# A change to a kernel

A Trainium2 kernel in raw Bass. Each change is traced through the code before it is run; then its result is given, and at the end why.

## The inputs

From the reference program:

~~~python
D_MODEL = 1024
BATCH = 1
SEQ = 256
DEPTH = 2
MLA_HEADS = 8
MLA_Q_LORA = 512
MLA_KV_LORA = 256
MLA_NOPE = 128
MLA_ROPE = 64
MLA_V = 128
ROPE_THETA = 10000.0
DIFF_HEADS = 8
DIFF_HEAD_DIM = 64
D_FF_DENSE = 2816
N_EXPERTS = 8
TOP_K = 2
D_FF_EXPERT = 3584
Q_BLOCK = 128
EPS = 1e-6
N_DENSE = (DEPTH + 1) // 2
N_MOE = DEPTH // 2
W_CQ = MLA_Q_LORA
W_CKV = MLA_KV_LORA
W_KR = MLA_ROPE
W_DQ = DIFF_HEADS * 2 * DIFF_HEAD_DIM
W_DK = DIFF_HEADS * 2 * DIFF_HEAD_DIM
W_DV = DIFF_HEADS * 2 * DIFF_HEAD_DIM
D_IN = W_CQ + W_CKV + W_KR + W_DQ + W_DK + W_DV
MLA_OUT = MLA_HEADS * MLA_V
DIFF_OUT = DIFF_HEADS * 2 * DIFF_HEAD_DIM
kernel_name = "hybrid_mla_diffattn_gated_moe_encoder"
~~~

The reference program's inputs, by name, type and shape:

~~~text
x: float32 [1, 256, 1024]
positions: int32 [1, 256]
attn_norm_g: float32 [2, 1024]
w_in: float32 [2, 1024, 3904]
w_gate: float32 [2, 1024, 2048]
mla_q_norm_g: float32 [2, 512]
mla_kv_norm_g: float32 [2, 256]
mla_w_uq: float32 [2, 512, 1536]
mla_w_ukv: float32 [2, 256, 2048]
mla_qn_nope_g: float32 [2, 128]
mla_qn_rope_g: float32 [2, 64]
mla_kn_nope_g: float32 [2, 128]
mla_kn_rope_g: float32 [2, 64]
diff_qn_g: float32 [2, 64]
diff_kn_g: float32 [2, 64]
diff_lam_q1: float32 [2, 64]
diff_lam_k1: float32 [2, 64]
diff_lam_q2: float32 [2, 64]
diff_lam_k2: float32 [2, 64]
diff_subln_g: float32 [2, 128]
w_branch_a: float32 [2, 1024, 1024]
w_branch_b: float32 [2, 1024, 1024]
w_out: float32 [2, 1024, 1024]
ffn_norm_g: float32 [2, 1024]
dense_w_gate: float32 [1, 1024, 2816]
dense_w_up: float32 [1, 1024, 2816]
dense_w_down: float32 [1, 2816, 1024]
moe_w_router: float32 [1, 1024, 8]
moe_w_gate: float32 [1, 8, 1024, 3584]
moe_w_up: float32 [1, 8, 1024, 3584]
moe_w_down: float32 [1, 8, 3584, 1024]
~~~

## The kernel

This version passes the check below. Parts that the changes do not touch are left out, as marked.

~~~python
from contextlib import ExitStack
import numpy as np
import concourse.bass as bass
from concourse import mybir
F32 = mybir.dt.float32
F32R = mybir.dt.float32r
I32 = mybir.dt.int32
ALU = mybir.AluOpType
ACT = mybir.ActivationFunctionType
AX = mybir.AxisListType
P = 128
T = 256
# ... lines 13 to 19 left out
ROPE = 64
# ... lines 21 to 25 left out
EXP_CHUNKS = 3584 // 512
# ... lines 27 to 48 left out
BANKS = ("proj0", "proj1", "stat", "score0", "score1", "trans", "ctx", "val")
PHASES = []
for _l in range(DEPTH):
    PHASES += [
        (("norm", _l, 0), 1, dict(stat=1, sq=2, rs=1, h=DB)),
        (("latent", _l), 1, dict(proj0=2, proj1=2, stat=3, val=1, sq=4, rs=3, lat=3, kr=1, s4=1, s5=1)),
        (("pair", _l), PAIRS, dict(proj0=4, proj1=3, stat=5, score0=3, score1=3, trans=4, ctx=4, val=3,
# ... lines 56 to 61 left out
    if _l % 2 == 0:
        PHASES += [
            (("dense0", _l), 1, dict(proj0=1, proj1=1, silu=1, hid=1, s0=1)),
            (("dense", _l), DENSE_CHUNKS // 2, dict(proj0=2, proj1=2, score0=2, score1=2, trans=2, ctx=2,
                                                    silu=2, hid=2, x=8, s0=1, s1=1, s2=1, s3=1)),
            (("dense1", _l), 1, dict(score0=1, score1=1, trans=1, ctx=1, x=4, s1=1)),
        ]
    else:
        PHASES += [
            (("route", _l), 1, dict(val=2, trans=2, ctx=2, score0=2, score1=2, htok=4, xtok=4)),
# ... lines 72 to 82 left out
MOE_PAIR = dict(proj0=14, proj1=14, trans=14, score0=2, score1=2, ctx=6, val=6, stat=2, hi=84, split=84, used=84,
# ... lines 84 to 93 left out
def slot_count(slot, k, rnd, pair, j=0):
    v = MOE_START.get(f"s{slot}", 0) + k
# ... lines 96 to 98 left out
def step_items(t):
# ... lines 100 to 104 left out
    if t == EXP_CHUNKS:
        return [down, gate, up]
    if t == 2 * EXP_CHUNKS:
# ... lines 108 to 111 left out
def build(nc, x_t, pos_row, pos_col, const, gains, lam_vecs, w_lat, w_heads, w_dqk, w_dv, w_gates, w_merge,
          w_gu, w_dn, w_router, w_exp, out):
    with ExitStack() as ctx:
# ... lines 115 to 118 left out
        slots = [sb(f"slot{s}", [SLOT]) for s in range(6)]
# ... lines 120 to 172 left out
        full = {b: sem(f"{b}_full") for b in BANKS}
        free = {b: sem(f"{b}_free") for b in BANKS}
        slot_full = [sem(f"slot{s}_full") for s in range(6)]
        slot_free = [sem(f"slot{s}_free") for s in range(6)]
# ... lines 177 to 209 left out
        xtok_ready = sem("xtok_ready")
        rounds_ready = sem("rounds_ready")
        gather_ready = sem("gather_ready")
        hi_ready = sem("hi_ready")
        split_ready = sem("split_ready")
        split_free = sem("split_free")
        he_hi_ready = sem("he_hi_ready")
        he_ready = sem("he_ready")
        hidT_hi_ready = sem("hidT_hi_ready")
        hidT_ready = sem("hidT_ready")
        scatter_ready = sem("scatter_ready")
        y_ready = sem("y_ready")
        comb_done = sem("comb_done")
        out_ready = sem("out_ready")
        out_sent = sem("out_sent")
        def c_(name):
            a, b = CONST[name]
            return cst[:, a:b]
        def g_(l, name, j=0):
            a = GAIN[name][0] + j
            return gn[:, l, a:a + 1]
        def blk(ap, b, n=P):
            return ap[:, b * n:(b + 1) * n]
        block = ctx.enter_context(nc.Block())
        @block.sync
        def _(sp):
            sp.dma_start(xT[:], x_t).then_inc(x_in, 16)
            for dst, src in ((cst[:], const), (gn[:], gains), (lamv[:], lam_vecs), (posr[:], pos_row),
                             (posc[:], pos_col)):
                sp.dma_start(dst, src).then_inc(const_in, 16)
            def load(slot, before, src, width=SLOT):
                sp.wait_ge(slot_free[slot], before + 1)
                sp.dma_start(slots[slot][:, 0:width], src).then_inc(slot_full[slot], 16)
            def one(arr, i):
                return arr[bass.ds(i, 1)].rearrange("a p n -> p (a n)")
            for l in range(DEPTH):
                load(4, count(("latent", l), "s4", 0), w_lat[l, :, 0:4096])
                load(5, count(("latent", l), "s5", 0), w_lat[l, :, 4096:4096 + 3072], 3072)
                with sp.Fori(0, PAIRS) as i:
                    for s, arr in enumerate((w_heads, w_dqk, w_dv, w_gates)):
                        load(s, count(("pair", l), f"s{s}", 0, i), one(arr, i + l * PAIRS), arr.shape[2])
                for s, piece in ((4, 0), (5, 1), (0, 2), (1, 3), (2, 4), (3, 5)):
                    load(s, count(("merge", l), f"s{s}", 0), w_merge[l, piece])
                if l % 2 == 0:
                    load(0, count(("dense0", l), "s0", 0), w_gu[0])
                    load(1, count(("dense", l), "s1", 0), w_dn[0], 2048)
                    with sp.Fori(0, DENSE_CHUNKS // 2) as i:
                        load(2, count(("dense", l), "s2", 0, i), one(w_gu, i * 2 + 1))
                        load(3, count(("dense", l), "s3", 0, i), one(w_dn, i * 2 + 1), 2048)
                        load(0, count(("dense", l), "s0", 0, i), one(w_gu, i * 2 + 2))
                        load(1, count(("dense", l), "s1", 1, i), one(w_dn, i * 2 + 2), 2048)
            sp.wait_ge(x_ready, count(("merge", 1), "x", 4))
            sp.dma_start(wr, w_router).then_inc(router_in, 16)
            def experts(rnd):
                with sp.Fori(0, EXPERTS // 2) as pair:
                    def step(t, j=0):
                        for kind, chunk, slot, used in step_items(t):
                            at = chunk * 3 + ("gate", "up", "down").index(kind)
                            idx = pair * (2 * EXP_CHUNKS * 3)
                            idx = idx + at if isinstance(j, int) else idx + j * 6 + at
                            load(slot, slot_count(slot, used, rnd, pair, j), one(w_exp, idx))
                    step(0)
                    for t0 in (1, EXP_CHUNKS + 1):
                        with sp.Fori(0, EXP_CHUNKS // 2) as j:
                            step(t0, j)
                            step(t0 + 1, j)
                        step(t0 + EXP_CHUNKS - 1)
            experts(0)
            sp.wait_ge(rounds_ready, 1)
            n = sp.value_load(nrnd[0:1, 0:1], min_val=1, max_val=MAX_ROUNDS)
            with sp.If(n > 1):
                with sp.Fori(1, n) as rnd:
                    experts(rnd)
            sp.wait_ge(out_ready, 1)
            sp.dma_start(out.rearrange("(t p) d -> p t d", p=P), acc).then_inc(out_sent, 16)
            sp.wait_ge(out_sent, 16)
        @block.tensor
        def _(pe):
            def take(bank, n):
                pe.wait_ge(free[bank], n + 1)
# ... lines 290 to 297 stand in the diff
                for k in range(DB):
                    if k % 4 == 0:
                        pe.wait_ge(sq_ready, count(ph, "sq", k // 4 + 1))
                    m = mm(o[:, 0:T], c_("ones"), merged[:, k], k, DB)
                m.then_inc(full["stat"], 1)
            def latent(l):
                ph = ("latent", l)
                need(4, count(ph, "s4", 0))
                for job in range(2):
                    o = take(f"proj{job}", count(ph, f"proj{job}", 0))
                    for b in range(2):
                        for k in range(DB):
                            if job == 0 and b == 0:
                                pe.wait_ge(h_ready, count(("norm", l, 0), "h", k + 1))
# ... lines 312 to 318 stand in the diff
                    for b in range(2 - job):
                        for k in range(DB):
# ... lines 321 to 327 stand in the diff
                    o = take("stat", count(ph, "stat", s))
                    for k, b in enumerate(blocks):
                        m = mm(o[:, 0:T], c_(ones), gates[:, b], k, len(blocks))
                    m.then_inc(full["stat"], 1)
                pe.wait_ge(lat_ready, count(ph, "lat", 3))
                o = take("val", count(ph, "val", 0))
                mm(o[:, 0:T], c_("rot"), gates[:, 14], 0, 1).then_inc(full["val"], 1)
            def pair(l, i):
                ph = ("pair", l)
                def cn(name, k):
                    return count(ph, name, k, i)
                def stat(g):
                    pe.wait_ge(sq_ready, cn("sq", g + 1))
                    o = take("stat", cn("stat", g))
                    w = T if g == 2 else 2 * T
                    mm(o[:, 0:w], c_("ones" if g < 2 else "half_ones"), sqp[:, g % 2, 0:w], 0, 1)\
                        .then_inc(full["stat"], 1)
                heads = slots[0][:, 0:2560]
                uq = heads[:, 0:1536].rearrange("p (k c) -> p k c", k=QLB)
                ukv = heads[:, 1536:2560].rearrange("p (k c) -> p k c", k=KLB)
                need(0, cn("s0", 0))
                pe.wait_ge(lat_ready, count(("latent", l), "lat", 2))
                o = take("proj0", cn("proj0", 0))
                for h in range(2):
                    for k in range(QLB):
                        m = mm(o[:, h * T:(h + 1) * T], blk(uq[:, k], h), latN[:, k], k, QLB)
                m.then_inc(full["proj0"], 1)
                o = take("proj1", cn("proj1", 0))
                for h in range(2):
                    for k in range(KLB):
                        m = mm(o[:, h * T:(h + 1) * T], blk(ukv[:, k], h), latN[:, QLB + k], k, KLB)
                m.then_inc(full["proj1"], 1)
                o = take("proj0", cn("proj0", 1))
                for k in range(QLB):
                    m = mm(o[:, 0:T], blk(uq[:, k], 2), latN[:, k], k, QLB)
                m.then_inc(full["proj0"], 1)
                o = take("val", cn("val", 0))
                for t in range(TT):
                    for k in range(KLB):
# ... lines 367 to 373 stand in the diff
                for m_, bank, job in ((0, "proj1", 1), (1, "proj0", 2)):
                    o = take(bank, cn(bank, job))
                    for h in range(2):
                        for k in range(DB):
# ... lines 378 to 384 stand in the diff
                for t in range(TT):
# ... lines 386 to 392 stand in the diff
                mm(o[:, 0:T], c_("rot"), qk[:, 2, 0:T], 0, 1).then_inc(full["val"], 1)
                stat(4)
                gw = slots[3][:].rearrange("p (k c) -> p k c", k=DB)
                def gate(bank, job, b0):
                    o = take(bank, cn(bank, job))
                    for b in range(2):
                        for k in range(DB):
                            m = mm(o[:, b * T:(b + 1) * T], blk(gw[:, k], b0 + b), hT[:, k], k, DB)
                    m.then_inc(full[bank], 1)
                pe.wait_ge(qk_ready, cn("qk", 5))
                pe.wait_ge(kr_ready, count(("latent", l), "kr", 1))
                for h in range(2):
                    o = take(f"score{h}", cn(f"score{h}", 0))
                    for q in range(TT):
                        mm(o[:, q * T:(q + 1) * T], qk[:, 0, h * T + q * P:h * T + (q + 1) * P],
                           qk[:, 1, h * T:(h + 1) * T], 0, 2)
                        m = mm(o[:, q * T:(q + 1) * T], qk[64 * h:64 * h + 64, 2, T + q * P:T + (q + 1) * P],
                               krT[64 * h:64 * h + 64, :], 1, 2)
                    m.then_inc(full[f"score{h}"], 1)
                need(3, cn("s3", 0))
                gate("proj1", 2, 0)
                def diff_scores(h):
                    if h == 0:
                        pe.wait_ge(qk_ready, cn("qk", 6))
                    for c in range(2):
                        o = take(f"score{c}", cn(f"score{c}", 1 + h))
                        for q in range(TT):
                            r = slice(64 * c, 64 * c + 64)
                            m = mm(o[:, q * T:(q + 1) * T], qk[r, 3, h * T + q * P:h * T + (q + 1) * P],
                                   qk[r, 4, h * T:(h + 1) * T], 0, 1)
                        m.then_inc(full[f"score{c}"], 1)
                def turn(n, src, ready, value):
                    pe.wait_ge(ready, value)
                    o = take("trans", cn("trans", n))
                    for k in range(TT):
                        for q in range(TT):
                            m = nc.tensor.transpose(o[:, k * T + q * P:k * T + (q + 1) * P],
                                                    src[:, q, k * P:(k + 1) * P], c_("ident"))
                    m.then_inc(full["trans"], 1)
                def weigh(n, v, ready):
                    pe.wait_ge(v_ready, ready)
                    pe.wait_ge(probT_ready, cn("pt", n + 1))
                    o = take("ctx", cn("ctx", n))
                    for k in range(TT):
                        m = mm(o[:, 0:T], v[:, k], probT[:, n % 2, k], k, TT)
                    m.then_inc(full["ctx"], 1)
                diff_scores(0)
                for h in range(2):
                    turn(h, prob[:, h], mla_prob, cn("pn", h + 1))
                for h in range(2):
# ... lines 443 to 449 stand in the diff
                    weigh(2 + h, v_diff[:, :, h * P:(h + 1) * P], cn("v", 2))
            def merge(l):
                ph = ("merge", l)
                jobs = [0, 0]
                def product(slot, b0, src, bank):
                    w = slots[slot][:].rearrange("p (k c) -> p k c", k=DB)
                    o = take(f"proj{bank}", count(ph, f"proj{bank}", jobs[bank]))
                    jobs[bank] += 1
                    for b in range(2):
                        for k in range(DB):
                            m = mm(o[:, b * T:(b + 1) * T], blk(w[:, k], b0 + b), src[:, k], k, DB)
                    m.then_inc(full[f"proj{bank}"], 1)
                pe.wait_ge(free["ctx"], count(("pair", l), "ctx", 4, PAIRS - 1) + 1)
# ... lines 463 to 469 stand in the diff
                    mm(o[:], c_("ones"), merged[:, 2 * g:2 * g + 2].rearrange("p a b -> p (a b)"), 0, 1)\
                        .then_inc(full["stat"], 1)
                pe.wait_ge(ob_ready, count(ph, "ob", 4))
# ... lines 473 to 490 stand in the diff
                    need(slot, count(ph, f"s{slot}", kslot, i))
                    for m_ in range(2):
                        o = take(f"proj{m_}", count(ph, f"proj{m_}", job, i))
                        for b in range(2):
                            for k in range(DB):
                                if ph[0] == "dense0" and m_ == 0 and b == 0:
# ... lines 497 to 503 stand in the diff
                    need(slot, kslot)
                    pe.wait_ge(hid_ready, hid_n)
                    for q, bank in enumerate(("score0", "score1", "trans", "ctx")):
                        o = take(bank, count(ph, bank, job, i))
                        for b in range(2):
# ... lines 509 to 515 stand in the diff
                    gate_up(loop, i, 2, 0, 0)
                    down(loop, i, 1, count(loop, "s1", 0, i), 0, count(loop, "hid", 0, i), 0)
                    gate_up(loop, i, 0, 0, 1)
                    down(loop, i, 3, count(loop, "s3", 0, i), 1, count(loop, "hid", 1, i), 1)
                down(last, 0, 1, count(last, "s1", 0), 0, count(last, "x", 0) * 0 + START[last]["hid"], 0)
            def route(l):
                ph = ("route", l)
                pe.wait_ge(router_in, 16)
                o = take("val", count(ph, "val", 0))
                for t in range(TT):
                    for k in range(DB):
                        if t == 0:
                            pe.wait_ge(h_ready, count(("norm", l, 1), "h", k + 1))
                        m = mm(o[:, t * EXPERTS:(t + 1) * EXPERTS], hT[:, k, t * P:(t + 1) * P],
                               wr[:, k * EXPERTS:(k + 1) * EXPERTS], k, DB)
                m.then_inc(full["val"], 1)
                for src, banks in ((hT, ("trans", "ctx")), (xT, ("score0", "score1"))):
                    for t in range(TT):
                        for half, bank in enumerate(banks):
                            o = take(bank, count(ph, bank, t))
                            for k in range(4):
                                m = nc.tensor.transpose(o[:, k * P:(k + 1) * P],
                                                        src[:, half * 4 + k, t * P:(t + 1) * P], c_("ident"))
                            m.then_inc(full[bank], 1)
                pe.wait_ge(sel_ready, 1)
                o = take("val", count(ph, "val", 1))
                E = EXPERTS
                mm(o[:, 0:E], c_("before"), rt[:, 0, 0], 0, 1)
                mm(o[:, E:2 * E], c_("before"), rt[:, 0, 1], 0, 2)
                mm(o[:, E:2 * E], c_("ones"), rt[:, 0, 0], 1, 2)
                mm(o[:, 2 * E:3 * E], c_("ones"), rt[:, 0, 0], 0, 2)
                mm(o[:, 2 * E:3 * E], c_("ones"), rt[:, 0, 1], 1, 2).then_inc(full["val"], 1)
            def experts(rnd):
                with pe.Fori(0, EXPERTS // 2) as pair_:
                    def cn(name, k, j=0, per_j=0):
                        return moe_count(name, k, rnd, pair_, j, per_j)
                    def gather(par, half):
                        if half == 0:
                            pe.wait_ge(gather_ready, cn("g", par + 1))
                        bank = ("ctx", "val")[half]
                        o = take(bank, cn(bank, par))
                        for b in range(4):
                            for t in range(TT):
                                c = (half * 4 + b) * P
                                m = mm(o[:, b * CAP:(b + 1) * CAP], htok[:, t, c:c + P], G[par][:, t], t, TT)
                        m.then_inc(full[bank], 1)
                    def scatter_matrix(par):
# ... lines 563 to 568 stand in the diff
                        pe.wait_ge(y_ready, cn("y", par + 1))
                        for t in range(TT):
                            for half, bank in enumerate(("ctx", "val")):
                                o = take(bank, cn(bank, 2 + 2 * par + t))
# ... lines 573 to 579 stand in the diff
                        par = 0 if t < EXP_CHUNKS else 1
                        def granule(n):
                            n = n + granules_before(t)
                            pe.wait_ge(split_ready, cn("split", n + 1, j, 12))
                            return w_hi[n % RING][:], w_lo[n % RING][:]
                        def gate_up(m_, n0):
                            o = take(f"proj{m_}", cn(f"proj{m_}", t, j, 2))
                            if t in (0, EXP_CHUNKS) and m_ == 0:
                                pe.wait_ge(he_ready, cn("he", par + 1))
                            for half in range(2):
                                h, lo_ = granule(n0 + half)
                                for k in range(4):
# ... lines 592 to 605 stand in the diff
                            looped = not isinstance(j, int)
                            if c == 0 and not looped:
                                for b in range(2):
                                    take(f"score{b}", cn(f"score{b}", own))
                            pe.wait_ge(hidT_ready, cn("ht", t, j, 2))
                            for half in range(2):
                                h, lo_ = granule(n0 + half)
                                for k in range(2):
                                    f = half * 2 + k
                                    for b in range(2):
                                        m = exact(ps[f"score{b}"][:], hidT_hi[:, f], hidT_lo[:, f],
# ... lines 617 to 626 stand in the diff
                            scatter_matrix(0)
                            gate_up(0, 0)
                            gate_up(1, 2)
                        elif t == EXP_CHUNKS:
                            gather(1, 0)
                            turn()
                            gather(1, 1)
# ... lines 634 to 644 stand in the diff
                            turn()
                            gate_up(1, 2)
                            down(4)
                    step(0)
                    for par, t0 in enumerate((1, EXP_CHUNKS + 1)):
                        step(t0)
                        step(t0 + 1)
                        with pe.Fori(1, EXP_CHUNKS // 2) as j:
                            step(t0, j)
                            step(t0 + 1, j)
                        step(t0 + EXP_CHUNKS - 1)
            pe.wait_ge(const_in, 80)
            for l in range(DEPTH):
                norm(l, 0)
                latent(l)
                with pe.Fori(0, PAIRS) as i:
                    pair(l, i)
                merge(l)
                norm(l, 1)
                if l % 2 == 0:
                    dense(l)
                else:
                    route(l)
            experts(0)
            pe.wait_ge(rounds_ready, 1)
            n = pe.value_load(nrnd[0:1, 0:1], min_val=1, max_val=MAX_ROUNDS)
            with pe.If(n > 1):
                with pe.Fori(1, n) as rnd:
                    experts(rnd)
        @block.scalar
        def _(act):
            def fresh(bank, n):
                act.wait_ge(full[bank], n + 1)
                return ps[bank]
            A = nc.scalar.activation
            def rsqrt(bank_n, at, width, mean):
                o = fresh("stat", bank_n)
                h, c = at
                out_, ms = rsp[:, h, c:c + width], msp[:, h, c:c + width]
                A(ms, o[:, 0:width], ACT.Identity, bias=eps[:, 0:1], scale=mean)
                A(out_, o[:, 0:width], ACT.Ln, bias=eps[:, 0:1], scale=mean)
                act.drain().then_inc(free["stat"], 1)
                A(out_, out_, ACT.Exp, scale=-0.5).then_inc(rs_ready, 1)
            def norm(l, which, x_value):
                ph = ("norm", l, which)
                if x_value:
                    act.wait_ge(x_ready, x_value)
                for half in range(2):
                    A(merged[:, half * 4:half * 4 + 4], xT[:, half * 4:half * 4 + 4], ACT.Square)\
                        .then_inc(sq_ready, 1)
                rsqrt(count(ph, "stat", 0), (0, 0), T, 1.0 / D)
            def latent(l):
                ph = ("latent", l)
                for g, (bank, job, b0, nb) in enumerate((("proj0", 0, 0, 2), ("proj1", 0, 2, 2),
                                                         ("proj0", 1, 4, 2), ("proj1", 1, 6, 1))):
                    o = fresh(bank, count(ph, bank, job))[:, 0:nb * T].rearrange("p (b t) -> p b t", t=T)
                    A(gates[:, 8 + b0:8 + b0 + nb], o, ACT.Copy)
                    A(gates[:, b0:b0 + nb], o, ACT.Square).then_inc(sq_ready, 1)
                    act.drain().then_inc(free[bank], 1)
                for s, n in enumerate((4 * P, 2 * P, ROPE)):
                    if s == 0:
                        act.wait_ge(h_ready, count(("norm", l, 0), "h", DB))
                    rsqrt(count(ph, "stat", s), (s // 2, (s % 2) * T), T, 1.0 / n)
            def pair(l, i):
                ph = ("pair", l)
                def cn(name, k):
                    return count(ph, name, k, i)
                def take(g, bank, job):
                    o = fresh(bank, cn(bank, job))
                    w = T if g == 2 else 2 * T
                    A(qk[:, g, 0:w], o[:, 0:w], ACT.Copy)
                    if g >= 2:
                        act.wait_ge(full["stat"], cn("stat", g - 1))
                    A(sqp[:, g % 2, 0:w], o[:, 0:w], ACT.Square).then_inc(sq_ready, 1)
                    act.drain().then_inc(free[bank], 1)
                def factors(g):
                    w = T if g == 2 else 2 * T
                    if g >= 2:
                        act.wait_ge(qk_ready, cn("qk", (1, 2, 3)[g - 2]))
                    rsqrt(cn("stat", g), (g % 2, 0), w, 1.0 / (P if g < 2 else ROPE))
                take(0, "proj0", 0)
                take(1, "proj1", 0)
                factors(0)
                take(2, "proj0", 1)
                factors(1)
                take(3, "proj1", 1)
                factors(2)
                take(4, "proj0", 2)
                factors(3)
                factors(4)
                for h in range(2):
                    act.wait_ge(mla_max, cn("mx", h + 1))
                    o = fresh(f"score{h}", cn(f"score{h}", 0))
                    for q in range(TT):
                        m = A(prob[:, h, q], o[:, q * T:(q + 1) * T], ACT.Exp, bias=nmx[:, 2 * h + q:2 * h + q + 1],
                              scale=MLA_SCALE, accum_out=sums[:, 2 * h + q:2 * h + q + 1])
                    m.then_inc(mla_exp, 1)
                    act.drain().then_inc(free[f"score{h}"], 1)
                def turned(n):
                    o = fresh("trans", cn("trans", n))
                    if n >= 2:
                        act.wait_ge(full["ctx"], cn("ctx", n - 1))
                    A(probT[:, n % 2].rearrange("p a b -> p (a b)"), o[:], ACT.Copy).then_inc(probT_ready, 1)
                    act.drain().then_inc(free["trans"], 1)
                def diff_exps(h):
                    act.wait_ge(diff_max, cn("dmx", h + 1))
# ... lines 751 to 781 left out
            def route(l):
                ph = ("route", l)
                for name, banks, dst, ready in (("h", ("trans", "ctx"), htok, htok_ready),
                                                ("x", ("score0", "score1"), acc, xtok_ready)):
                    for t in range(TT):
                        for half, bank in enumerate(banks):
                            o = fresh(bank, count(ph, bank, t))
                            A(dst[:, t, half * 512:(half + 1) * 512], o[:], ACT.Copy).then_inc(ready, 1)
# ... lines 790 to 792 left out
            def experts(rnd):
                with act.Fori(0, EXPERTS // 2) as pair_:
                    def cn(name, k, j=0, per_j=0):
                        return moe_count(name, k, rnd, pair_, j, per_j)
                    def gathered(par):
                        for half, bank in enumerate(("ctx", "val")):
                            o = fresh(bank, cn(bank, par))
                            A(he_hi[par][:, half * 4:half * 4 + 4].rearrange("p a b -> p (a b)"), o[:], ACT.Copy)\
                                .then_inc(he_hi_ready, 1)
                    def scatter_matrix(par):
                        o = fresh("stat", cn("stat", par))
                        act.wait_ge(comb_done, cn("comb", par) + 1)
                        A(S[:], o[:, 0:T], ACT.Copy).then_inc(scatter_ready, 1)
                        act.drain().then_inc(free["stat"], 1)
                    def outputs(par):
                        if par:
                            act.wait_ge(comb_done, cn("comb", par) + 1)
                        for b in range(2):
                            o = fresh(f"score{b}", cn(f"score{b}", par))
# ... lines 812 to 814 left out
                            act.drain().then_inc(free[f"score{b}"], 1)
                    def step(t, j=0):
                        items = step_items(t)
                        def high(n):
                            kind, chunk, slot, used = items[n // 2]
                            if n % 2 == 0:
                                act.wait_ge(slot_full[slot], slot_count(slot, used, rnd, pair_, j) * 16 + 16)
                            g = granules_before(t) + n
                            act.wait_ge(split_free, cn("used", g + 1, j, 12))
                            A(w_hi[g % RING][:], slots[slot][:, n % 2 * GRAN:(n % 2 + 1) * GRAN], ACT.Copy)\
# ... lines 825 to 833 left out
                        if t == 0:
# ... lines 835 to 838 left out
                            scatter_matrix(0)
                            high(3)
                            silu_of_gate()
                        elif t == EXP_CHUNKS:
# ... lines 843 to 852 left out
                            scatter_matrix(1)
                        elif t == 2 * EXP_CHUNKS:
# ... lines 855 to 868 left out
                    for t0 in (1, EXP_CHUNKS + 1):
                        with act.Fori(0, EXP_CHUNKS // 2) as j:
                            step(t0, j)
                            step(t0 + 1, j)
                        step(t0 + EXP_CHUNKS - 1)
# ... lines 874 to 905 left out
        def _(dve):
            V = nc.vector
            def fresh(bank, n):
                dve.wait_ge(full[bank], n + 1)
# ... lines 910 to 914 left out
            def setup():
                V.memset(eps[:], EPS).then_inc(eps_set, 1)
                for n, s in enumerate(slot_free + list(free.values()) + [comb_done, scatter_ready] + [split_free] * RING):
# ... lines 918 to 956 left out
            def root(value, at, width):
                dve.wait_ge(rs_ready, value)
                h, c = at
                y, m_ = rsp[:, h, c:c + width], msp[:, h, c:c + width]
                V.scalar_tensor_tensor(m_, m_, -0.5, y, ALU.mult, ALU.mult)
                dve.drain()
                V.tensor_tensor(m_, m_, y, ALU.mult)
                dve.drain()
                V.scalar_tensor_tensor(y, m_, 1.5, y, ALU.add, ALU.mult)
# ... lines 966 to 987 left out
            def pair(l, i):
# ... lines 989 to 1013 left out
                for h in range(2):
                    o = fresh(f"score{h}", cn(f"score{h}", 0))
# ... lines 1016 to 1019 left out
                def diff_logits(h):
                    for c in range(2):
                        o = fresh(f"score{c}", cn(f"score{c}", 1 + h))
                        V.scalar_tensor_tensor(dprob[:, h, c].rearrange("p a b -> p (a b)"),
                                               dist[:].rearrange("p a b -> p (a b)"),
                                               cst[:, bass.ds(i * 2 + (CONST["slope"][0] + h), 1)], o[:],
                                               ALU.mult, ALU.add).then_inc(free[f"score{c}"], 1)
# ... lines 1027 to 1069 left out
            def merge(l):
                ph = ("merge", l)
                jobs = [0, 0]
                def job(bank):
                    o = fresh(f"proj{bank}", count(ph, f"proj{bank}", jobs[bank]))
# ... lines 1075 to 1083 left out
                for half in range(2):
                    for bank in range(2):
                        b = 4 * half + 2 * bank
                        V.tensor_tensor(two(merged, b), job(bank)[:], two(gates, b), ALU.mult)\
                            .then_inc(free[f"proj{bank}"], 1)
                    for bank in range(2):
                        b = 4 * half + 2 * bank
                        V.tensor_tensor(tmp[:].rearrange("p a b -> p (a b)"), job(bank)[:], two(gates, DB + b), ALU.mult)\
                            .then_inc(free[f"proj{bank}"], 1)
# ... lines 1093 to 1096 left out
                for half in range(2):
                    for bank in range(2):
                        b = 4 * half + 2 * bank
                        V.tensor_tensor(two(xT, b), two(xT, b), job(bank)[:], ALU.add).then_inc(x_ready, 1)
                        dve.drain().then_inc(free[f"proj{bank}"], 1)
            def dense(l):
# ... lines 1103 to 1107 left out
                def add(ph, job, i):
                    for q, bank in enumerate(("score0", "score1", "trans", "ctx")):
# ... lines 1110 to 1113 left out
                first, loop, last = ("dense0", l), ("dense", l), ("dense1", l)
                hidden(first, 0, 0, 0)
# ... lines 1116 to 1121 left out
            def route(l):
# ... lines 1123 to 1128 left out
                def best(src, m_, f_, onehot):
                    V.tensor_reduce(sc1[:, m_], src, AX.X, ALU.max)
                    dve.drain()
                    for t in range(TT):
                        V.scalar_tensor_tensor(sc[:, t], src[:, t], sc1[:, m_, t:t + 1], c_("first_wins"),
# ... lines 1134 to 1175 left out
            def experts(rnd):
                place, wt = rt[:, 7], rt[:, 6]
                with dve.Fori(0, EXPERTS // 2) as pair_:
# ... lines 1179 to 1188 left out
                    def gathered(par):
                        for half, bank in enumerate(("ctx", "val")):
                            dve.wait_ge(he_hi_ready, cn("hehi", 2 * par + half + 1))
                            h = he_hi[par][:, half * 4:half * 4 + 4].rearrange("p a b -> p (a b)")
                            m = V.tensor_tensor(he_lo[par][:, half * 4:half * 4 + 4].rearrange("p a b -> p (a b)"),
                                                ps[bank][:], h.bitcast(F32), ALU.subtract)
                            if half:
                                m.then_inc(he_ready, 1)
                            dve.drain().then_inc(free[bank], 1)
                    def combined(par):
                        for t in range(TT):
                            for half, bank in enumerate(("ctx", "val")):
                                o = fresh(bank, cn(bank, 2 + 2 * par + t))
                                a = acc[:, t, half * 512:(half + 1) * 512]
                                m = V.tensor_tensor(a, a, o[:], ALU.add)
                                if t and half:
                                    m.then_inc(comb_done, 1)
                                dve.drain().then_inc(free[bank], 1)
                    def step(t, j=0):
                        items = step_items(t)
                        def low(n):
                            kind, chunk, slot, used = items[n // 2]
                            g = granules_before(t) + n
                            dve.wait_ge(hi_ready, cn("hi", g + 1, j, 12))
                            V.tensor_tensor(w_lo[g % RING][:], slots[slot][:, n % 2 * GRAN:(n % 2 + 1) * GRAN],
                                            w_hi[g % RING][:].bitcast(F32), ALU.subtract).then_inc(split_ready, 1)
                            if n % 2:
                                dve.drain().then_inc(slot_free[slot], 1)
# ... lines 1217 to 1236 left out
                        elif t == EXP_CHUNKS:
# ... lines 1238 to 1247 left out
                        elif t == 2 * EXP_CHUNKS:
# ... lines 1249 to 1262 left out
                    for t0 in (1, EXP_CHUNKS + 1):
                        with dve.Fori(0, EXP_CHUNKS // 2) as j:
                            step(t0, j)
                            step(t0 + 1, j)
                        step(t0 + EXP_CHUNKS - 1)
# ... lines 1268 to 1288 left out
def constants():
# ... lines 1290 to 1303 left out
    half = ROPE // 2
    freq = np.float32(10000.0) ** (-np.arange(half, dtype=np.float32) / np.float32(half))
    put("inv_freq", freq[p % half][:, None])
    put("slope", -(2.0 ** -(np.arange(1, HEADS + 1))) * (1 / DIFF_SCALE))
    return c
def layout(a):
# ... lines 1310 to 1346 left out
    E, C = EXPERTS, EXP_CHUNKS
# ... lines 1348 to 1367 left out
~~~

## The check

Each version is built for the chip and then run in the instruction-level simulator with its race detector on. The run must end, and the outputs must be finite and agree with the reference within bounds. A version can fail by a data race, a semaphore race, a deadlock, NaN or inf, wrong values, a read of memory that it has not written, or a refusal by the build. The simulator fills memory that was never written with NaN and refuses most reads of bytes that still belong to an earlier tile.

## Change 1, to the kernel above

~~~diff
--- before.py
+++ after.py
@@ -290,8 +290,14 @@
                 return ps[bank]
             def need(slot, before):
                 pe.wait_ge(slot_full[slot], before * 16 + 16)
-            def mm(out_, lhsT, rhs, k, n, **kw):
-                return nc.tensor.matmul(out_, lhsT, rhs, start=(k == 0), stop=(k == n - 1), **kw)
+            owed = []
+            def release(sem_):
+                owed.append(sem_)
+            def mm(out_, lhsT, rhs, k, n):
+                m = nc.tensor.matmul(out_, lhsT, rhs, start=(k == 0), stop=(k == n - 1))
+                if owed and k < n - 1:
+                    m.then_inc(owed.pop(0), 1)
+                return m
             def norm(l, which):
                 ph = ("norm", l, which)
                 o = take("stat", count(ph, "stat", 0))
@@ -312,7 +318,7 @@
                             c = (k * 4 + job * 2 + b) * P
                             m = mm(o[:, b * T:(b + 1) * T], slots[4][:, c:c + P], hT[:, k], k, DB)
                     m.then_inc(full[f"proj{job}"], 1)
-                nc.tensor.drain().then_inc(slot_free[4], 1)
+                release(slot_free[4])
                 need(5, count(ph, "s5", 0))
                 for job in range(2):
                     o = take(f"proj{job}", count(ph, f"proj{job}", 1))
@@ -321,7 +327,7 @@
                             c = (k * 3 + job * 2 + b) * P
                             m = mm(o[:, b * T:(b + 1) * T], slots[5][:, c:c + P], hT[:, k], k, DB)
                     m.then_inc(full[f"proj{job}"], 1)
-                nc.tensor.drain().then_inc(slot_free[5], 1)
+                release(slot_free[5])
                 for s, (sq_n, ones, blocks) in enumerate(((2, "ones", range(0, 4)), (3, "ones", range(4, 6)),
                                                           (4, "half_ones", range(6, 7)))):
                     pe.wait_ge(sq_ready, count(ph, "sq", sq_n))
@@ -367,7 +373,7 @@
                         m = mm(o[:, t * T:(t + 1) * T], latN[:, QLB + k, t * P:(t + 1) * P],
                                ukv[:, k, 2 * P:4 * P], k, KLB)
                 m.then_inc(full["val"], 1)
-                nc.tensor.drain().then_inc(slot_free[0], 1)
+                release(slot_free[0])
                 stat(0)
                 dqk = slots[1][:].rearrange("p (m k c) -> p m k c", m=2, k=DB)
                 need(1, cn("s1", 0))
@@ -378,7 +384,7 @@
                             m = mm(o[:, h * T:(h + 1) * T], blk(dqk[:, m_, k], h), hT[:, k], k, DB)
                     m.then_inc(full[bank], 1)
                     stat(1 + m_)
-                nc.tensor.drain().then_inc(slot_free[1], 1)
+                release(slot_free[1])
                 dv = slots[2][:, 0:2048].rearrange("p (k c) -> p k c", k=DB)
                 need(2, cn("s2", 0))
                 o = take("val", cn("val", 1))
@@ -386,7 +392,7 @@
                     for k in range(DB):
                         m = mm(o[:, t * T:(t + 1) * T], hT[:, k, t * P:(t + 1) * P], dv[:, k], k, DB)
                 m.then_inc(full["val"], 1)
-                nc.tensor.drain().then_inc(slot_free[2], 1)
+                release(slot_free[2])
                 stat(3)
                 pe.wait_ge(qk_ready, cn("qk", 3))
                 o = take("val", cn("val", 2))
@@ -443,7 +449,7 @@
                     weigh(h, v_mla[:, :, h * P:(h + 1) * P], cn("v", 1))
                 diff_scores(1)
                 gate("proj0", 3, 2)
-                nc.tensor.drain().then_inc(slot_free[3], 1)
+                release(slot_free[3])
                 for h in range(2):
                     turn(2 + h, dprob[:, h, 0], diff_prob, cn("w", h + 1))
                 for h in range(2):
@@ -463,7 +469,7 @@
                 need(4, count(ph, "s4", 0))
                 product(4, 0, oaT, 0)
                 product(4, 2, oaT, 1)
-                nc.tensor.drain().then_inc(slot_free[4], 1)
+                release(slot_free[4])
                 pe.wait_ge(sq_ready, count(ph, "sq", 1))
                 for g in range(4):
                     o = take("stat", count(ph, "stat", g))
@@ -473,18 +479,18 @@
                 need(5, count(ph, "s5", 0))
                 product(5, 0, obT, 0)
                 product(5, 2, obT, 1)
-                nc.tensor.drain().then_inc(slot_free[5], 1)
+                release(slot_free[5])
                 for slot, src in ((0, oaT), (1, obT)):
                     need(slot, count(ph, f"s{slot}", 0))
                     product(slot, 0, src, 0)
                     product(slot, 2, src, 1)
-                    nc.tensor.drain().then_inc(slot_free[slot], 1)
+                    release(slot_free[slot])
                 pe.wait_ge(merged_ready, count(ph, "mg", 4))
                 for slot in (2, 3):
                     need(slot, count(ph, f"s{slot}", 0))
                     product(slot, 0, merged, 0)
                     product(slot, 2, merged, 1)
-                    nc.tensor.drain().then_inc(slot_free[slot], 1)
+                    release(slot_free[slot])
             def dense(l):
                 def gate_up(ph, i, slot, kslot, job):
                     w = slots[slot][:].rearrange("p (m k c) -> p m k c", m=2, k=DB)
@@ -497,7 +503,7 @@
                                     pe.wait_ge(h_ready, count(("norm", l, 1), "h", k + 1))
                                 m = mm(o[:, b * T:(b + 1) * T], blk(w[:, m_, k], b), hT[:, k], k, DB)
                         m.then_inc(full[f"proj{m_}"], 1)
-                    nc.tensor.drain().then_inc(slot_free[slot], 1)
+                    release(slot_free[slot])
                 def down(ph, i, slot, kslot, job, hid_n, parity):
                     w = slots[slot][:, 0:2048].rearrange("p (f c) -> p f c", f=2)
                     h = hid[parity][:, 0:2 * T].rearrange("p (f t) -> p f t", f=2)
@@ -509,7 +515,7 @@
                             for f in range(2):
                                 m = mm(o[:, b * T:(b + 1) * T], blk(w[:, f], 2 * q + b), h[:, f], f, 2)
                         m.then_inc(full[bank], 1)
-                    nc.tensor.drain().then_inc(slot_free[slot], 1)
+                    release(slot_free[slot])
                 first, loop, last = ("dense0", l), ("dense", l), ("dense1", l)
                 gate_up(first, 0, 0, 0, 0)
                 with pe.Fori(0, DENSE_CHUNKS // 2) as i:
@@ -563,6 +569,8 @@
                         o = take("stat", cn("stat", par))
                         for t in range(TT):
                             m = nc.tensor.transpose(o[:, t * P:(t + 1) * P], Gw[:, t], c_("ident"))
+                            if owed and t == 0:
+                                m.then_inc(owed.pop(0), 1)
                         m.then_inc(full["stat"], 1)
                     def combine(par):
                         pe.wait_ge(scatter_ready, cn("st", par + 1) + 1)
@@ -573,7 +581,9 @@
                                 mm(o[:], S[:, t * P:(t + 1) * P], yrow[:, half * 512:(half + 1) * 512], 0, 1)\
                                     .then_inc(full[bank], 1)
                     def exact(o, a_hi, a_lo, w_h, w_l, first, last):
-                        nc.tensor.matmul(o, a_hi, w_h, start=first, stop=False)
+                        m = nc.tensor.matmul(o, a_hi, w_h, start=first, stop=False)
+                        if owed:
+                            m.then_inc(owed.pop(0), 1)
                         nc.tensor.matmul(o, a_hi, w_l, start=False, stop=False)
                         return nc.tensor.matmul(o, a_lo, w_h, start=False, stop=last)
                     def step(t, j=0):
@@ -592,14 +602,18 @@
                                     kk = half * 4 + k
                                     m = exact(o[:], he_hi[par][:, kk], he_lo[par][:, kk], blk(h, k, 512),
                                               blk(lo_, k, 512), kk == 0, kk == DB - 1)
-                                m.then_inc(split_free, 1)
-                            nc.tensor.drain().then_inc(full[f"proj{m_}"], 1)
+                                if half == 0:
+                                    m.then_inc(split_free, 1)
+                            m.then_inc(full[f"proj{m_}"], 1)
+                            release(split_free)
                         def turn():
                             pe.wait_ge(hid_ready, cn("hid", t, j, 2))
                             o = take("trans", cn("trans", t - 1, j, 2))
                             for f in range(4):
                                 m = nc.tensor.transpose(o[:, f * CAP:(f + 1) * CAP], hid_e[:, f * P:(f + 1) * P],
                                                         c_("ident"))
+                                if owed and f < 3:
+                                    m.then_inc(owed.pop(0), 1)
                             m.then_inc(full["trans"], 1)
                         def down(n0):
                             own, c = divmod(t - 1, EXP_CHUNKS)
@@ -617,10 +631,12 @@
                                                   h[:, k * D + b * 512:k * D + (b + 1) * 512],
                                                   lo_[:, k * D + b * 512:k * D + (b + 1) * 512],
                                                   c == 0 and f == 0 and not looped, c == EXP_CHUNKS - 1 and f == 3)
-                                m.then_inc(split_free, 1)
-                            if c == EXP_CHUNKS - 1:
-                                nc.tensor.drain().then_inc(full["score0"], 1)
-                                nc.tensor.drain().then_inc(full["score1"], 1)
+                                        if c == EXP_CHUNKS - 1 and f == 3:
+                                            m.then_inc(full[f"score{b}"], 1)
+                                if half == 0 or c < EXP_CHUNKS - 1:
+                                    m.then_inc(split_free, 1)
+                                else:
+                                    release(split_free)
                         if t == 0:
                             gather(0, 0)
                             gather(0, 1)
@@ -634,11 +650,12 @@
                             down(0)
                             gate_up(0, 2)
                             gate_up(1, 4)
+                            scatter_matrix(1)
                             combine(0)
-                            scatter_matrix(1)
                         elif t == 2 * EXP_CHUNKS:
                             turn()
                             down(0)
+                            nc.tensor.drain().then_inc(owed.pop(0), 1)
                             combine(1)
                         else:
                             gate_up(0, 0)
~~~

### Trace

1. The hunks, in order.
   - `mm` gains a build-time list `owed`. `release(sem_)` appends to it, and the next `mm` with `k < n - 1` pops one entry as its increment. The `**kw` argument goes.
   - latent: the drains for `slot_free[4]` and `slot_free[5]` become releases.
   - pair: the same for slots 0, 1, 2 and 3.
   - merge: slots 4, 5, 0, 1, 2, 3.
   - dense: `gate_up` and `down` release `slot_free[slot]`.
   - experts: `scatter_matrix`, `exact` and `turn` may pop. In `gate_up`, `split_free` stays on the last matmul of half 0 and is owed for half 1, and `full[proj]` moves to the last matmul. `down` puts `full[score b]` on the final matmul of each bank.
   - t == EXP_CHUNKS: `scatter_matrix(1)` moves before `combine(0)`. t == 2*EXP_CHUNKS: one drain pops an entry.

2. Is an increment on a later matmul a valid release of an earlier matmul's weights? The Trainium skill (TensorE: Matmul & The Clock Gate) says MATMULs start and complete in program order, and only LDWEIGHTS is pulled ahead. The popping matmul completes after every matmul traced before it, and those have consumed their loaded weights. A pulled-ahead LDWEIGHTS belongs to a later matmul. The ordering idea holds, so what remains is whether each entry is popped once per execution.

3. Can one instruction get two increments? `mm` pops only for `k < n - 1`, while `full` goes on the matmul with `k == n - 1`. `scatter_matrix` pops at t == 0 and signals at t == 1. `turn` pops at f < 3 and signals at f == 3. `exact` pops on its first matmul and returns its third. No printed `mm` call passes a keyword, so dropping `**kw` breaks no call.

4. Latent, l = 0. `norm` starts with `owed` empty. `release(slot_free[4])` is followed by `need(5, ...)` and a matmul with k = 0, n = 8, which pops. Could slot 5's load need slot 4's release? SP issues `load(4)` and then `load(5)` before any later use of slot 4, so no. `release(slot_free[5])` is popped by the stat matmul k = 0 of 4. `owed` is empty after that, since the `rot` matmul has n = 1 and the list is already clear.

5. Pair, a `Fori` body traced once, entered with `owed` = [].
   - Slot 0: `stat(0)` is a (0, 1) matmul and pops nothing. The first `dqk` matmul pops it, after `need(1, ...)`. SP loads slot 1 of this trip before slot 0 of the next.
   - Slot 1: popped by the first `dv` matmul.
   - Slot 2: `stat(3)`, `rot` and `stat(4)` are (0, 1). The first score matmul, `0, 2`, pops it.
   - Slot 3: released after `gate("proj0", 3, 2)`. This phase's `turn` uses a plain transpose and pops nothing. The first matmul of `weigh(2, ...)`, k = 0 of TT = 2, pops it.

   Exit state is [], equal to entry state. Trips 0, 1 and 3 behave alike, with one increment per slot per trip.

6. Merge. Slot 4 is owed across four (0, 1) stat matmuls and popped by `product(5, 0, ...)`. Slot 5 is popped by slot 0's product, slot 0 by slot 1's, slot 1 by slot 2's, slot 2 by slot 3's. Slot 3 is left owed at the end and popped by `norm(l, 1)`, matmul k = 0 of 8. That norm waits for `sq_ready`, which follows from `x_ready` through the projection banks, not from slot 3's release. The list is empty at `dense`.

7. Dense, l = 0. D_FF_DENSE = 2816 with 256-wide chunks gives 11 chunks, and `DENSE_CHUNKS // 2` gives 5 trips. The question is whether the body's entry and exit lists agree.
   - Before the loop, `gate_up(first, 0, 0, 0, 0)` ends with `owed` = [slot_free[0]].
   - Body, `gate_up(loop, i, 2, 0, 0)`: its first matmul is given the `slot_free[0]` increment. Then [slot_free[2]].
   - `down(loop, i, 1, ...)`: matmul f = 0 of 2 gets `slot_free[2]`. Then [slot_free[1]].
   - `gate_up(loop, i, 0, 0, 1)`: first matmul gets `slot_free[1]`. Then [slot_free[0]].
   - `down(loop, i, 3, ...)`: first matmul gets `slot_free[0]`. Then [slot_free[3]].
   - After the loop, `down(last, 0, 1, ...)`: first matmul gets `slot_free[3]`. Then [slot_free[1]].

   Entry is [slot_free[0]] and exit is [slot_free[3]]. The body is traced once, so at run time each trip gives slot 0 two increments and slot 3 none. Slot 3's single increment lies after the loop.

8. Numbers for slot 3. `setup` visits every `slot_free` for an initial increment (its tail is left out, but `before + 1` in `load` assumes one). With 8 heads two per trip, pair uses slot 3 four times and merge once, so `slot_free[3]` reaches 1 + 4 + 1 = 6.
   - Trip 0: SP waits for before + 1 = 5 + 1 = 6 and loads. `slot_full[3]` becomes 96. PE's `down(..., 3, ...)` passes at 96. Its matmuls finish, and no increment on `slot_free[3]` follows.
   - Trip 1: SP loads slot 2, whose release came from trip 0's `down(1)`. It then reaches `load(3, count(("dense", l), "s3", 0, i), ...)`, which waits for 7. The value stays 6.
   - PE in trip 1 runs `gate_up` on slot 2, `down` on slot 1 and `gate_up` on slot 0, all from data SP loaded in trip 0. Then `need(3, ...)` waits for `slot_full[3]` >= 112 while the value is 96.

   The next increment of `slot_free[3]` is in `down(last, ...)`, after PE has left the loop. SP waits for PE and PE waits for SP.

9. Could the surplus on slot 0 cause a race first? In trip 0, SP's `load(0, ...)` waits for the pre-loop release, which trip 0's first matmul gives correctly. The first surplus increment is trip 1's first matmul. SP's next slot 0 wait follows `load(3)` of trip 1, where SP is already stuck. All increments of this semaphore between setup and the hang come from PE's in-order matmuls. No wait is met early before the hang.

10. The remaining places. In the experts, `split_free` is the owed kind carried between steps, and a list holding only that semaphore can cross a loop edge in balance. Moving `scatter_matrix(1)` before `combine(0)` writes only the stat bank. ACT's copy into `S` still waits for `comb_done`, and DVE's increment for that follows combine 0. So `S` is not overwritten early. These phases come after the dense loop and are not reached.

11. Weighing. The deferral is sound on the engine's ordering, and latent, pair and merge balance. The dense loop does not: its first matmul repeats the pre-loop slot 0 release, and slot 3's release is pushed past the loop. This is certain on every schedule and is met in the second trip of layer 0. The forecast is a deadlock between SP at `load(3)` and PE at `need(3)`.

Verdict before the run: it deadlocks (chance of passing: 2 in 100).

### Result

The version deadlocked.

~~~text
DeadlockException: Deadlock detected!
simulate(): machine quiescent with 5 timeline(s) still parked — deadlock:
  Core 0: SP waits for PE, PE waits for SP.
  The program has branches, so an instruction said to be still to come may never run.
  Core 0: SP is stuck at I-8075 (FusedRegOps, just before kernel.py:242): slot3_free (Sem125) is 6 and must be >= 7. PE I-1463 (Matmult, kernel.py:297) would add 1, but comes 56 instructions after I-1393, where PE is stuck; 8 more instructions would add to it.
  Core 0: PE is stuck at I-1393 (RegisterAlu, just before kernel.py:297): slot0_full (Sem116) is 112 and must be >= 128. SP I-139 (DMACopy, kernel.py:242) adds 16 on each pass of its loop, and SP is stuck in that loop at I-8075; 8 more instructions would add to it.
  Core 0: PL is stuck at I-8067 (EventSemaphore): barrier_Pool_Activation_PE_DVE_SP_gather (Sem96) is 0 and must be >= 4. SP I-8064 (Drain, just after kernel.py:284) would add 1, but comes 160 instructions after I-8075, where SP is stuck; 3 more instructions would add to it.
  Core 0: DVE is stuck at I-6632 (RegisterAlu, just before kernel.py:1123): proj1_full (Sem101) is 24 and must be >= 25. PE I-1356 (Matmult, kernel.py:297) adds 1 on each pass of its loop, and PE is stuck in that loop at I-1393; 32 more instructions would add to it.
  Core 0: ACT is stuck at I-4947 (RegisterAlu, just before kernel.py:793): proj0_full (Sem100) is 28 and must be >= 29. PE I-1337 (Matmult, kernel.py:297) adds 1 on each pass of its loop, and PE is stuck in that loop at I-1393; 33 more instructions would add to it.
~~~

## Trying a fix

Step 7 found this list imbalance. SP at I-8075 is step 8's slot 3 wait, 6 against 7; I-1463 is the post-loop pop. PE stops earlier than step 8 says, at slot 0: slot0_full is 112, and trip 1 needs 128.

~~~diff
--- before.py
+++ after.py
@@ -519,4 +519,5 @@
                 first, loop, last = ("dense0", l), ("dense", l), ("dense1", l)
                 gate_up(first, 0, 0, 0, 0)
+                nc.tensor.drain().then_inc(owed.pop(0), 1)
                 with pe.Fori(0, DENSE_CHUNKS // 2) as i:
                     gate_up(loop, i, 2, 0, 0)
@@ -524,4 +525,5 @@
                     gate_up(loop, i, 0, 0, 1)
                     down(loop, i, 3, count(loop, "s3", 0, i), 1, count(loop, "hid", 1, i), 1)
+                    nc.tensor.drain().then_inc(owed.pop(0), 1)
                 down(last, 0, 1, count(last, "s1", 0), 0, count(last, "x", 0) * 0 + START[last]["hid"], 0)
             def route(l):
~~~

The dense body now starts and ends with an empty list, so each trip releases slots 2, 1, 0 and 3 once, and the last slot 1 release goes to the next norm. The printed expert loops also enter and leave empty. The remaining risk is there: a `split_free` owed across `hid_ready` or `hidT_ready` could stall ACT if its left-out order and `RING` leave too little room. That makes a pass likely, not certain. Chance of passing: 82 in 100.

The patched version passed the check.

The run confirms that both dense drains together close the deadlock; neither was tested alone, and the patched version was not run on a chip. The patch cures the fault: each trip's list starts and ends empty. It gives up the deferral for the pre-loop slot 0 release and for each trip's slot 3 release, which use drains as before the change. The forecast's stall of ACT, a guess about left-out lines, did not appear. The printed code shows no other loop edge to mend.

## Why change 1 failed

The deciding rule comes from the code: a pop made while tracing happens once, but its increment runs on every trip, so the list must be the same at loop entry and exit. Before the change, each slot's drain stood in the traced body beside the matmuls that read the slot.

A chip would hang too: the waits are unsatisfiable by the code's own counts, which the Trainium skill (Debugging Trainium Hangs) lists as a cause of hangs. Not run on a chip.

The trace in hindsight. The verdict before the run was right, and step 7's entry and exit lists decided it. The SP half of step 8 holds.

Step 8 is false on PE. "all from data SP loaded in trip 0" holds only for slot 1: trip 1's slot 2 data comes from trip 1's `load(2, ...)`, and its slot 0 data was never loaded, so "Then `need(3, ...)` waits" is never reached in that trip. Step 11 repeats this with "PE at `need(3)`".

Step 10 gave no count for the expert loops; counted, they enter and leave with an empty list. Steps 7 and 8 inferred the chunk and pair counts and the setup increment from left-out lines; the reported 6 fits the latter two.

To carry over. When releases are deferred through a Python list while a `Fori` body is traced once, write down the list at loop entry and exit and require them equal, semaphore by semaphore. Then follow both queues in load order to find where each one parks.
